# A change to a kernel

A Trainium2 kernel in Tile. Each change is traced through the code before it is run; then its result is given, and at the end why.

## The inputs

From the reference program:

~~~python
D_MODEL = 1024
BATCH = 1
SEQ = 1024
DEPTH = 2
HEAD_DIM = 64
EPS = 1e-6
SWA_Q_HEADS = 8
SWA_KV_HEADS = 2
SWA_GROUP = SWA_Q_HEADS // SWA_KV_HEADS
WINDOW = 128
BLOCK = 128
SWA_WIDTH = SWA_Q_HEADS * HEAD_DIM
KV_WIDTH = SWA_KV_HEADS * HEAD_DIM
SSM_WIDTH = D_MODEL // 2
SSM_GROUP_CH = 16
SSM_GROUPS = SSM_WIDTH // SSM_GROUP_CH
SSM_STATE = 64
DT_MIN = 0.001
DT_MAX = 0.1
EVEN_IN = SWA_WIDTH + 2 * KV_WIDTH + SSM_WIDTH
EVEN_MIX = SWA_WIDTH + SSM_WIDTH
SB_HEADS = D_MODEL // HEAD_DIM
SB_WIDTH = SB_HEADS * HEAD_DIM
SB_BLOCK = 128
D_FF = -(-8 * D_MODEL // (3 * 256)) * 256
N_EVEN = (DEPTH + 1) // 2
N_ODD = DEPTH // 2
kernel_name = "hybrid_swa_s5_stickbreaking_trunk"
_drawn_inputs = setup_inputs
def setup_inputs(seed: int = 0) -> dict:
    key = jax.random.key(seed)
    ks = jax.random.split(key, 26)
    E, O, L = N_EVEN, N_ODD, DEPTH
    G, N, P = SSM_GROUPS, SSM_STATE, SSM_GROUP_CH
    n = jnp.arange(N, dtype=jnp.float32)
    log_dt = jax.random.uniform(ks[13], (E, G), jnp.float32,
                                math.log(DT_MIN), math.log(DT_MAX))
    return {
        "x": _normal(ks[0], (BATCH, SEQ, D_MODEL), 1.0),
        "even_norm": _gain(ks[1], (E, D_MODEL)),
        "even_w_in": _normal(ks[2], (E, D_MODEL, EVEN_IN), D_MODEL ** -0.5),
        "q_norm": _gain(ks[3], (E, HEAD_DIM)),
        "k_norm": _gain(ks[4], (E, HEAD_DIM)),
        "sinks": _normal(ks[5], (E, SWA_Q_HEADS), 0.5),
        "ssm_a_re": -0.5 * jnp.exp(0.02 * jax.random.normal(ks[6], (E, G, N), jnp.float32)),
        "ssm_a_im": jnp.pi * n + 0.01 * jax.random.normal(ks[7], (E, G, N), jnp.float32),
        "ssm_b_re": _normal(ks[8], (E, G, N, P), (2 * P) ** -0.5),
        "ssm_b_im": _normal(ks[9], (E, G, N, P), (2 * P) ** -0.5),
        "ssm_c_re": _normal(ks[10], (E, G, P, N), N ** -0.5),
        "ssm_c_im": _normal(ks[11], (E, G, P, N), N ** -0.5),
        "ssm_d": _normal(ks[12], (E, SSM_WIDTH), 0.5),
        "ssm_log_dt": log_dt,
        "ssm_w_glu": _normal(ks[14], (E, SSM_WIDTH, SSM_WIDTH), SSM_WIDTH ** -0.5),
        "ssm_b_glu": _normal(ks[15], (E, SSM_WIDTH), 0.02),
        "even_w_out": _normal(ks[16], (E, EVEN_MIX, D_MODEL), EVEN_MIX ** -0.5),
        "odd_norm": _gain(ks[17], (O, D_MODEL)),
        "odd_w_in": _normal(ks[18], (O, D_MODEL, 3 * SB_WIDTH), D_MODEL ** -0.5),
        "odd_w_out": _normal(ks[19], (O, SB_WIDTH, D_MODEL), SB_WIDTH ** -0.5),
        "ffn_norm": _gain(ks[20], (L, D_MODEL)),
        "ffn_w_gate": _normal(ks[21], (L, D_MODEL, D_FF), D_MODEL ** -0.5),
        "ffn_w_up": _normal(ks[22], (L, D_MODEL, D_FF), D_MODEL ** -0.5),
        "ffn_w_down": _normal(ks[23], (L, D_FF, D_MODEL), D_FF ** -0.5),
    }
def setup_inputs(seed=0):
    import zlib
    import numpy as np
    out = dict(_drawn_inputs(seed))
    spreads = {}
    factors = {'even_norm': 8.0,
     'q_norm': 8.0,
     'k_norm': 8.0,
     'sinks': 200.0,
     'ssm_a_re': 200.0,
     'ssm_b_re': 3.165,
     'ssm_b_im': 3.225,
     'ssm_c_re': 3.173,
     'ssm_c_im': 3.136,
     'ssm_w_glu': 2.765,
     'ssm_b_glu': 29.208,
     'odd_norm': 4.589,
     'ffn_norm': 2.827}
    for name, (base, spread) in spreads.items():
        noise = np.random.default_rng([zlib.crc32(name.encode()), seed]).standard_normal(out[name].shape)
        drawn = base * np.exp(spread * noise) if base else spread * noise
        out[name] = __import__('jax').numpy.asarray(drawn.astype(out[name].dtype))
    for name, factor in factors.items():
        out[name] = (out[name] * factor).astype(out[name].dtype)
    return out
~~~

## The kernel

This version passes the check below. Parts that the changes do not touch are left out, as marked.

~~~python
import math
from contextlib import ExitStack
import numpy as np
import concourse.bass as bass
import concourse.tile as tile
from concourse import mybir
from concourse._compat import with_exitstack
from concourse.masks import make_identity
# ... lines 9 to 14 stand in the diff
PSUM = bass.MemoryType.PSUM
DRAM = bass.MemoryType.DRAM
P = 128
DM = 1024
L = 1024
KD = DM // P
NT = L // P
EPS = 1e-6
NEG = -1.0e30
HD = 64
NQH = 8
G = 32
NS = 64
PC = 16
CH = 8
SW = 512
DFF = 2816
NF = DFF // P
SBH = 16
TWO_PI = 2.0 * math.pi
CW1 = float(np.float32(6.28125))
CW2 = float(np.float32(np.float64(np.frombuffer(
    (np.frombuffer(np.float32(TWO_PI - 6.28125).tobytes(), np.uint32) & 0xFFFFF000).tobytes(),
    np.float32)[0])))
CW3 = float(np.float32(TWO_PI - CW1 - CW2))
RND = 12582912.0
TABLES = {
    AF.Exp: "natural_log_exp_and_others",
    AF.Ln: "natural_log_exp_and_others",
# ... lines 44 to 46 left out
    AF.Silu: "silu_and_others",
}
class Trunk:
    def __init__(self, ctx, tc, io):
        self.tc, self.nc, self.io = tc, tc.nc, io
        nc = self.nc
        self.cp = ctx.enter_context(tc.tile_pool(name="const", bufs=1, side="left"))
        self.rawp = ctx.enter_context(tc.tile_pool(name="raw", bufs=3, side="left"))
        self.wp = ctx.enter_context(tc.tile_pool(name="w", bufs=3, side="left"))
        self.smp = ctx.enter_context(tc.tile_pool(name="small", bufs=4, side="left"))
        self.dp = ctx.enter_context(tc.tile_pool(name="scratch", bufs=1, space=DRAM))
# ... lines 58 to 63 stand in the diff
        want = TABLES[func]
        nosync = mybir.DependencyInfo(mybir.DependencyClass.NoSync, mybir.DependencyReason.DATA)
        if want != self.act_set:
            load = nc.scalar.preload_act_table_set(want)
            for u in self.act_users:
                tc.add_manual_dep(load.ins, u, nosync, reason="table set in use")
            if self.act_load is not None:
                tc.add_manual_dep(load.ins, self.act_load, nosync, reason="table set order")
            self.act_set, self.act_load, self.act_users = want, load.ins.name, []
        i = nc.scalar.activation(out=out, in_=in_, func=func, **kw)
        tc.add_manual_dep(i.ins, self.act_load, nosync, reason="table set loaded")
        self.act_users.append(i.ins.name)
        return i
    def bcast(self, dst, src):
        self.nc.sync.dma_start(out=dst, in_=src.partition_broadcast(P))
    def split(self, src, hi, lo):
        self.nc.scalar.activation(out=hi, in_=src, func=AF.Copy)
        self.nc.vector.tensor_tensor(out=lo, in0=src, in1=hi.bitcast(F32), op=ALU.subtract)
    def weight(self, src, a, b, pool=None):
        raw = self.rawp.tile([P, a, b], F32, tag="raw", name="raw")
        self.nc.sync.dma_start(out=raw, in_=src)
        w = (pool or self.wp).tile([P, 2, a, b], F32R, tag="w8", name="w8")
# ... lines 86 to 112 stand in the diff
            hi, lo = dst(kh)
            self.split(ps, hi, lo)
    def mm3(self, out, ah, al, bh, bl, start, stop):
        nc = self.nc
        nc.tensor.matmul(out, ah, bh, start=start, stop=False)
        nc.tensor.matmul(out, ah, bl, start=False, stop=False)
        nc.tensor.matmul(out, al, bh, start=False, stop=stop)
    def s5_common(self, cp, tp, psp):
        nc, io = self.nc, self.io
        def small(name, *shape):
            return cp.tile([P, *shape], F32, name=name)
        V, A = nc.vector, nc.scalar
# ... lines 125 to 129 left out
        for t in range(9):
            nc.vector.memset(tau[:, t:t + 1], float(t))
        dt = small("dt", G)
        self.bcast(dt, io["ssm_log_dt"][0])
        self.act(out=dt, in_=dt, func=AF.Exp)
        arai = tp.tile([G, 2, 2, NS], F32, name="arai")
        for i, nm in enumerate(("ssm_a_re", "ssm_a_im")):
            for h in range(2):
                nc.sync.dma_start(out=arai[:, i, h], in_=io[nm][0])
        ps = psp.tile([P, 2, G], F32, tag="B", name="ps_a")
# ... lines 140 to 142 left out
        V.tensor_copy(out=ar, in_=ps[:, 0])
        V.tensor_copy(out=ai, in_=ps[:, 1])
# ... lines 145 to 147 left out
        kk, r = small("kk", G), small("rr", G)
        V.tensor_scalar(out=kk, in0=th, scalar1=1.0 / TWO_PI, scalar2=RND, op0=ALU.mult, op1=ALU.add)
        V.tensor_scalar(out=kk, in0=kk, scalar1=-RND, scalar2=None, op0=ALU.add)
        V.scalar_tensor_tensor(out=r, in0=kk, scalar=-CW1, in1=th, op0=ALU.mult, op1=ALU.add)
        V.scalar_tensor_tensor(out=r, in0=kk, scalar=-CW2, in1=r, op0=ALU.mult, op1=ALU.add)
        V.scalar_tensor_tensor(out=r, in0=kk, scalar=-CW3, in1=r, op0=ALU.mult, op1=ALU.add)
        V.tensor_scalar(out=r, in0=r, scalar1=3.1415925, scalar2=-3.1415925, op0=ALU.min, op1=ALU.max)
# ... lines 155 to 174 left out
        V.tensor_scalar(out=ur[:, :, 1], in0=kk, scalar1=-2.0, scalar2=1.0, op0=ALU.mult, op1=ALU.add)
# ... lines 176 to 188 left out
        V.tensor_copy(out=pr[:, 0], in_=ur[:, :, 8])
        V.tensor_scalar(out=pi[:, 0], in0=ui[:, :, 8], scalar1=sgn, scalar2=None, op0=ALU.mult)
# ... lines 191 to 196 left out
        V.reciprocal(out=den, in_=den)
        V.tensor_scalar(out=lm, in0=lr[:, :, 1], scalar1=-1.0, scalar2=None, op0=ALU.add)
# ... lines 199 to 206 left out
        V.tensor_scalar(out=wi, in0=wi, scalar1=sgn, scalar2=None, op0=ALU.mult)
        V.tensor_scalar(out=li, in0=li, scalar1=sgn, scalar2=None, op0=ALU.mult)
# ... lines 209 to 226 left out
        x0, xs = small("x0", G, PC), small("xs", G, PC)
# ... lines 228 to 233 left out
        V.tensor_scalar(out=c0[:, :, 1], in0=c0[:, :, 1], scalar1=-1.0, scalar2=None, op0=ALU.mult)
        V.tensor_copy(out=c1[:, :, 0], in_=c0[:, :, 1])
        V.tensor_copy(out=c1[:, :, 1], in_=c0[:, :, 0])
        for src, dst in ((c0, x0), (c1, xs)):
            ps = psp.tile([P, 4, P], F32, tag="B", name="ps_c")
# ... lines 239 to 251 left out
    def s5_eighth(self, e, S, ep, psp, ut):
        nc = self.nc
        V, A, TT = nc.vector, nc.scalar, nc.vector.tensor_tensor
# ... lines 255 to 265 left out
        ps = psp.tile([P, 4, P], F32, tag="B", name="ps_v")
# ... lines 267 to 269 left out
        A.activation(out=el[:, :, 0:128], in_=ps, func=AF.Copy)
        A.activation(out=el[:, :, 128:192], in_=ps[:, :, 0:64], func=AF.Copy)
# ... lines 272 to 275 left out
        ps = psp.tile([P, 4, P], F32, tag="B", name="ps_k")
# ... lines 277 to 279 left out
        kp = ep.tile([PC, 4, 240], F32, tag="kp", name="kp")
        nc.gpsimd.memset(kp[:, :, 0:112], 0.0)
        TT(out=kp[:, :, 112:128], in0=ps[:PC, :, 0:16], in1=S["d16"][:, gs], op=ALU.add)
        A.activation(out=kp[:, :, 128:240], in_=ps[:PC, :, 16:128], func=AF.Copy)
        tp = ep.tile([P, 4, P], F32, tag="tp", name="tp", bufs=2)
# ... lines 285 to 287 left out
        st = ep.tile([P, 4, P], F32, tag="st", name="st")
# ... lines 289 to 302 left out
        pe = psp.tile([P, 4, P], F32, tag="B", name="ps_e")
        pw = psp.tile([P, 4, P], F32, tag="B", name="ps_w")
# ... lines 305 to 315 left out
        for j in range(4):
            V.tensor_tensor_scan(out=gv[:, j], data0=S["mg"][:, g0 + j, 8:9].to_broadcast([P, P]),
                                 data1=sv[:, j], initial=0.0, op0=ALU.mult, op1=ALU.add)
        A.activation(out=gw[0:64], in_=gv[64:128], func=AF.Copy)
        A.activation(out=gw[64:128], in_=gv[0:64], func=AF.Copy)
        V.memset(hv[:, :, 0:1], 0.0)
        TT(out=sv, in0=gw, in1=st, op=ALU.mult)
        TT(out=gv, in0=gv, in1=ct, op=ALU.mult)
        TT(out=hv[:, :, 1:128], in0=gv[:, :, 0:127], in1=sv[:, :, 0:127], op=ALU.subtract)
        py = psp.tile([P, 4, P], F32, tag="Y", name="ps_y", bufs=2)
        for j in range(4):
            nc.tensor.matmul(py[:, j], ut[:, j], tp[:, j], start=True, stop=False)
# ... lines 328 to 330 left out
    def even(self, right):
        nc, io, tc = self.nc, self.io, self.tc
        V, A, TT = nc.vector, nc.scalar, nc.vector.tensor_tensor
        w_in = io["even_w_in"][0].rearrange("(k p) n -> p k n", p=P)
        es = ExitStack()
        def pool(name, bufs=1, side="left", **kw):
            return es.enter_context(tc.tile_pool(name=name, bufs=bufs, side=side, **kw))
        psp = pool("psE", 3, space=PSUM)
        cpool = pool("s5c")
        qp = pool("qkv")
        utp = pool("ut", 5)
        hs = ExitStack()
        hpool = hs.enter_context(tc.tile_pool(name="hnTE", bufs=1, side="right"))
        hh = hpool.tile([P, KD, L], F32R, name="hh")
        hl = hpool.tile([P, KD, L], F32R, name="hl")
        us = ExitStack()
        upool = us.enter_context(tc.tile_pool(name="uc", bufs=1, side="right"))
        uc = upool.tile([P, G, CH, PC], F32, name="uc")
        with tc.tile_pool(name="n0", bufs=2, side="left") as npool:
            gain = npool.tile([P, DM], F32, name="gain0", bufs=1)
            self.bcast(gain, io["even_norm"][0])
# ... lines 352 to 358 stand in the diff
            ps = [psp.tile([P, SW], F32, tag="A", name="ps_u") for _ in range(3)]
            ps.append(psp.tile([P, SW], F32, tag="Y", name="ps_u", bufs=2))
            for kp in range(4):
                w = self.weight(w_in[:, 2 * kp:2 * kp + 2, 768:1280], 2, SW)
                for kk in range(2):
                    k = 2 * kp + kk
                    for i in range(4):
                        ts_ = bass.DynSlice(s0 + i, P, step=CH)
                        self.mm3(ps[i], hh[:, k, ts_], hl[:, k, ts_], w[:, 0, kk], w[:, 1, kk], k == 0, k == KD - 1)
            for i in range(4):
                src = ps[i].rearrange("c (g p) -> c g p", p=PC)
                if i % 2:
                    V.tensor_copy(out=uc[:, :, s0 + i], in_=src)
                else:
                    A.activation(out=uc[:, :, s0 + i], in_=src, func=AF.Copy)
# ... lines 374 to 376 left out
        for q in range(4):
            ut = utp.tile([P, 8, P], F32, tag="ut", name="ut")
            for hlf in range(2):
                ps = psp.tile([P, 4, P], F32, tag="B", name="ps_ut")
# ... lines 381 to 384 left out
            uts.append(ut)
        us.close()
        with tc.tile_pool(name="s5t", bufs=1, side="right") as stp:
            S = self.s5_common(cpool, stp, psp)
        qT = qp.tile([P, 4, L], F32, name="qT")
        kT = qp.tile([P, L], F32, name="kT")
        vv = qp.tile([P, NT, P], F32, name="vv")
        gq = qp.tile([P, 1], F32, name="gq")
        gk = qp.tile([P, 1], F32, name="gk")
# ... lines 394 to 396 left out
        V.tensor_scalar(out=gq, in0=gq, scalar1=HD ** -0.5, scalar2=None, op0=ALU.mult)
# ... lines 398 to 407 left out
        def headnorm(ps, nh, out):
            sq = tp_.tile([P, nh * HD], F32, tag="sv" if nh == 8 else "sq2", name="sq")
            ss = self.smp.tile([P, nh], F32, tag=f"ss{nh}", name="ss")
# ... lines 411 to 421 left out
        def proj_q(t0):
            ps = [psp.tile([P, SW], F32, tag="A", name="ps_q") for _ in range(3)]
            ps.append(psp.tile([P, SW], F32, tag="Y", name="ps_q", bufs=2))
            for kp in range(4):
                w = self.weight(w_in[:, 2 * kp:2 * kp + 2, 0:512], 2, SW)
                for kk in range(2):
                    k = 2 * kp + kk
                    for i in range(4):
                        ts_ = slice((t0 + i) * P, (t0 + i + 1) * P)
                        self.mm3(ps[i], hh[:, k, ts_], hl[:, k, ts_], w[:, 0, kk], w[:, 1, kk], k == 0, k == KD - 1)
            for i in range(4):
# ... lines 433 to 435 left out
                pt = psp.tile([P, 4, P], F32, tag="B", name="ps_qT")
# ... lines 437 to 439 left out
        def proj_kv():
            w = [self.weight(w_in[:, 4 * i:4 * i + 4, 512:768], 4, 256) for i in range(2)]
            for t in range(NT):
                ps = psp.tile([P, 256], F32, tag="A", name="ps_kv")
                ts_ = slice(t * P, (t + 1) * P)
# ... lines 445 to 450 left out
                pt = psp.tile([P, P], F32, tag="B", name="ps_kT")
# ... lines 452 to 457 left out
        self.a16 = right.enter_context(tc.tile_pool(name="a16", bufs=4, side="right"))
        mixA = [self.a16.tile([P, 2, 4, 512], F32R, tag="a16", name="mixA") for _ in range(2)]
        def swa(n):
# ... lines 461 to 463 left out
            s_ = self.wp.tile([P, NQH, 2, P], F32, tag="w8", name="s_")
# ... lines 465 to 467 left out
                ps = [psp.tile([P, 2, 2, P], F32, tag="A", name="ps_s") for _ in range(2)]
# ... lines 469 to 490 left out
            po = psp.tile([P, 4, P], F32, tag="A", name="ps_o")
            for kv in range(2):
                for bi, kb in enumerate(range(lo_b, 2)):
                    pt = psp.tile([P, 4, P], F32, tag="B", name="ps_pT")
# ... lines 495 to 508 left out
            self.split(po, mx[:, 0, :, c0:c0 + P], mx[:, 1, :, c0:c0 + P])
        pys = []
        yTs = []
        for e in range(8):
            if e % 2 == 0:
                yg = self.rawp.tile([P, CH, 8, PC], F32, tag="raw", name="yg")
            q, hf = divmod(e, 2)
            pys.append(self.s5_eighth(e, S, ep, psp, uts[q][:, 4 * hf:4 * hf + 4]))
            swa(e)
            if hf:
# ... lines 519 to 521 left out
                yT = utp.tile([P, L], F32, tag="ut", name="yT")
                for b in range(2):
                    ps = psp.tile([P, 4, P], F32, tag="B", name="ps_yT")
# ... lines 525 to 527 left out
                yTs.append(yT)
        mixS = [self.a16.tile([P, 2, 4, 512], F32R, tag="a16", name="mixS") for _ in range(2)]
        bg = qp.tile([P, 4], F32, name="bg")
        nc.sync.dma_start(out=bg, in_=io["ssm_b_glu"][0].rearrange("(j p) -> p j", p=P))
        wg = io["ssm_w_glu"][0].rearrange("(k p) n -> p k n", p=P)
        for j in range(4):
            w = ep.tile([P, 4, P], F32, tag=("sv", "gv")[j % 2], name="wglu")
            nc.sync.dma_start(out=w, in_=wg[:, :, j * P:(j + 1) * P])
            for h in range(2):
                ps = psp.tile([P, 512], F32, tag="A", name="ps_g")
                for k in range(4):
                    nc.tensor.matmul(ps, w[:, k], yTs[k][:, h * 512:(h + 1) * 512], start=(k == 0), stop=(k == 3))
                sg = ep.tile([P, 512], F32, tag=("gw", "hv")[h], name="sg")
                self.act(out=sg, in_=ps, func=AF.Sigmoid, bias=bg[:, j:j + 1])
                TT(out=sg, in0=sg, in1=yTs[j][:, h * 512:(h + 1) * 512], op=ALU.mult)
# ... lines 543 to 617 stand in the diff
                    for j in range(2):
                        self.mm3(ps, hs[j][:, 0, ts_], hs[j][:, 1, ts_], w[j][:, 0, cc], w[j][:, 1, cc],
# ... lines 620 to 637 stand in the diff
        tmp = tp.tile([P, P], F32, tag="lt", name="cb")
        identb = cp.tile([P, P], BF16, name="identb")
        V.tensor_copy(out=identb, in_=self.ident)
        maskb = cp.tile([P, P], BF16, name="maskb")
        nc.gpsimd.memset(tmp, 0.0)
        nc.gpsimd.affine_select(out=tmp, in_=tmp, pattern=[[-1, P]], base=0, channel_multiplier=1,
                                compare_op=ALU.is_gt, fill=NEG)
# ... lines 645 to 674 stand in the diff
                    ts_ = slice((t % 4) * P, (t % 4 + 1) * P)
                    self.mm3(ps, hk[:, 0, k % 4, ts_], hk[:, 1, k % 4, ts_], w[k // 4][:, 0, k % 4],
# ... lines 677 to 684 stand in the diff
            qs = slice(i * P, (i + 1) * P)
            off = 0 if n != 640 else 128
            zt = psz.tile([P, 2, 512], F32, tag="Z", name="ps_z")
            lt = tp.tile([P, 2, 512], F32, tag="lt", name="lt")
            sp = tp.tile([P, 2, 512], F32, tag="sp", name="sp", bufs=5)
            def flat(t):
# ... lines 691 to 697 stand in the diff
                e = min(n, 512 - off)
                parts = [(heads[0], flat(zt)[:, 0:e], 0, e)]
                if n > e:
                    parts.append((heads[0], flat(zt)[:, e:n], e, n))
            for a_, b_, st in ((0, 0, True), (0, 1, False)):
                for h, z, k0, k1 in parts:
                    hs = slice(64 * h, 64 * h + 64)
                    nc.tensor.matmul(z, qd[hs, a_, qs], kd[hs, b_, k0:k1], start=st, stop=False)
            for h, z, k0, k1 in parts:
                if k1 == n:
                    nc.tensor.matmul(z[:, n - P - k0:n - k0], identb, maskb, start=False, stop=False,
                                     skip_group_check=True)
            for h, z, k0, k1 in parts:
                hs = slice(64 * h, 64 * h + 64)
                nc.tensor.matmul(z, qd[hs, 1, qs], kd[hs, 0, k0:k1], start=False, stop=True)
            z, l, s_ = cut(zt), cut(lt), cut(sp)
            A.activation(out=l, in_=z, func=AF.Abs)
            self.act(out=l, in_=l, func=AF.Exp, scale=-1.0)
            self.act(out=l, in_=l, func=AF.Ln, bias=1.0)
            V.scalar_tensor_tensor(out=s_, in0=z, scalar=0.0, in1=l, op0=ALU.max, op1=ALU.add)
            views = [sp[:, j, :n] for j in range(2)] if len(heads) == 2 else [s_]
            for v_ in views:
                V.tensor_tensor_scan(out=v_[:, ::-1], data0=ones.to_broadcast([P, n]), data1=v_[:, ::-1],
                                     initial=0.0, op0=ALU.mult, op1=ALU.add)
            TT(out=s_, in0=z, in1=s_, op=ALU.subtract)
            self.act(out=s_, in_=s_, func=AF.Exp)
            return views
        def combine(p, qp, h, w0, w1, v):
            po = psz.tile([P, 2, P], F32, tag="O", name="ps_O", bufs=1)
            jobs = []
            for kp in range(qp + 1):
                pt = psz.tile([P, 2, 2, P], F32, tag="T", name="ps_T", bufs=1)
                wt = tp.tile([P, 2, 2, 2, P], F32R, tag="wt", name="wt")
                last = kp == qp
                for kk in range(2):
                    kb = 2 * kp + kk
                    if not (last and kk):
                        nc.tensor.transpose(pt[:, kk, 0], w0[:, kb * P:(kb + 1) * P], self.ident)
                    nc.tensor.transpose(pt[:, kk, 1], w1[:, kb * P:(kb + 1) * P], self.ident)
                if last:
                    for kk in range(2):
                        self.split(pt[:, kk, kk:], wt[:, 0, kk, kk:], wt[:, 1, kk, kk:])
                else:
                    self.split(pt, wt[:, 0], wt[:, 1])
                for kk in range(2):
                    for s_ in range(2):
                        jobs.append((2 * kp + kk, kk if last else 0, wt[:, s_, kk]))
            jobs.append(jobs.pop(1))
# ... lines 746 to 789 stand in the diff
@with_exitstack
def trunk_kernel(ctx: ExitStack, tc: tile.TileContext, io, out):
    tr = Trunk(ctx, tc, io)
    right = ctx.enter_context(ExitStack())
    mixA, mixS = tr.even(right)
    def mixed_even(half, k):
        u = mixA[half] if k < 4 else mixS[half]
# ... lines 797 to 821 stand in the diff
    from concourse.bass_utils import run_bass_kernel_spmd
    nc = bacc.Bacc("TRN2", target_bir_lowering=False, num_devices=1)
    arrays, io = {}, {}
    for name in INPUTS:
        a = np.ascontiguousarray(inputs[name])
        arrays[f"in_{name}"] = a
        io[name] = nc.dram_tensor(f"in_{name}", a.shape, mybir.dt.from_np(a.dtype), kind="ExternalInput").ap()
    out = nc.dram_tensor("out_0", (1, L, DM), F32, kind="ExternalOutput").ap()
    with tile.TileContext(nc) as tc:
        trunk_kernel(tc, io, out)
    r = run_bass_kernel_spmd(nc, [arrays], core_ids=[0])
    return r.results[0]["out_0"]
~~~

## The check

Each version is built for the chip and then run in the instruction-level simulator with its race detector on. The run must end, and the outputs must be finite and agree with the reference within bounds. A version can fail by a data race, a semaphore race, a deadlock, NaN or inf, wrong values, a read of memory that it has not written, or a refusal by the build. The simulator fills memory that was never written with NaN and refuses most reads of bytes that still belong to an earlier tile. Tile gives a tile its slot at its first write; tiles of one tag take their slots in the order in which the code first writes them, while other ready work may be reordered; a deadlock over slots is found when the kernel is built. The race detector takes semaphore waits and drains, with what follows from them, as order. Queue order serves between TensorE's matmuls and transposes, except in the row-tile case below; on another engine it does not order a compute instruction's write after an earlier compute instruction's read, whatever the distance. It also counts as data races, when nothing orders them, two engines on one PSUM bank and 32-partition quadrant, reads included; two matmuls from different row tiles of one tiling mode into one bank and quadrant; and two Pool instructions in which different Q7 cores both read or both write the same 16 partitions, the cores being counted from each operand's start partition. A wait on an engine's compute instruction covers its earlier compute instructions. Most reads of SBUF or PSUM bytes last written under another tensor's name are refused, padding included.

## Change 1, to the kernel above

~~~diff
--- before.py
+++ after.py
@@ -9,6 +9,7 @@
 F32 = mybir.dt.float32
 F32R = mybir.dt.float32r
 BF16 = mybir.dt.bfloat16
+I32 = mybir.dt.int32
 AF = mybir.ActivationFunctionType
 ALU = mybir.AluOpType
 AX = mybir.AxisListType
@@ -58,6 +59,7 @@
         cp = self.cp
         self.ident = cp.tile([P, P], F32, name="ident")
         make_identity(nc, self.ident)
+        self.x = [None] * NT
         self.act_set, self.act_load, self.act_users = None, None, []
     def act(self, out, in_, func, **kw):
         nc, tc = self.nc, self.tc
@@ -86,27 +88,32 @@
         self.split(raw, w[:, 0], w[:, 1])
         return w
     def rstd(self, ss, n, scale):
-        nc = self.nc
+        V = self.nc.vector
         v = self.smp.tile([P, n], F32, tag=f"v{n}", name="v")
         y = self.smp.tile([P, n], F32, tag=f"y{n}", name="y")
         t = self.smp.tile([P, n], F32, tag=f"t{n}", name="t")
-        nc.vector.tensor_scalar(out=v, in0=ss, scalar1=scale, scalar2=EPS, op0=ALU.mult, op1=ALU.add)
-        self.act(out=t, in_=v, func=AF.Ln)
-        self.act(out=y, in_=t, func=AF.Exp, scale=-0.5)
-        nc.vector.tensor_tensor(out=t, in0=v, in1=y, op=ALU.mult)
-        nc.vector.tensor_tensor(out=t, in0=t, in1=y, op=ALU.mult)
-        nc.vector.tensor_scalar(out=t, in0=t, scalar1=-0.5, scalar2=1.5, op0=ALU.mult, op1=ALU.add)
-        nc.vector.tensor_tensor(out=y, in0=y, in1=t, op=ALU.mult)
+        V.tensor_scalar(out=v, in0=ss, scalar1=scale, scalar2=EPS, op0=ALU.mult, op1=ALU.add)
+        V.tensor_scalar(out=t.bitcast(I32), in0=v.bitcast(I32), scalar1=1, scalar2=None,
+                        op0=ALU.logical_shift_right)
+        V.tensor_scalar(out=y.bitcast(I32), in0=t.bitcast(I32), scalar1=-1.0, scalar2=float(0x5F3759DF),
+                        op0=ALU.mult, op1=ALU.add)
+        for _ in range(3):
+            if n == 1:
+                V.scalar_tensor_tensor(out=t, in0=v, scalar=y, in1=y, op0=ALU.mult, op1=ALU.mult)
+            else:
+                V.tensor_tensor(out=t, in0=v, in1=y, op=ALU.mult)
+                V.tensor_tensor(out=t, in0=t, in1=y, op=ALU.mult)
+            V.tensor_scalar(out=t, in0=t, scalar1=-0.5, scalar2=1.5, op0=ALU.mult, op1=ALU.add)
+            V.tensor_tensor(out=y, in0=y, in1=t, op=ALU.mult)
         return y
-    def norm_tile(self, xt, gain, tmp_pool, ps_pool, dst):
+    def norm_tile(self, xt, gain, xn, ps_tile, dst):
         nc = self.nc
-        xn = tmp_pool.tile([P, DM], F32, tag="xn", name="xn")
         ss = self.smp.tile([P, 1], F32, tag="ss", name="ss")
         nc.scalar.activation(out=xn, in_=xt, func=AF.Square, accum_out=ss)
         r = self.rstd(ss, 1, 1.0 / DM)
         nc.vector.scalar_tensor_tensor(out=xn, in0=xt, scalar=r, in1=gain, op0=ALU.mult, op1=ALU.mult)
         for kh in range(2):
-            ps = ps_pool.tile([P, 4, P], F32, tag="B", name="psT")
+            ps = ps_tile()
             for j in range(4):
                 k = kh * 4 + j
                 nc.tensor.transpose(ps[:, j], xn[:, k * P:(k + 1) * P], self.ident)
@@ -352,7 +359,8 @@
             for t in range(NT):
                 xt = npool.tile([P, DM], F32, tag="xt", name="xt")
                 nc.sync.dma_start(out=xt, in_=io["x"][0, t * P:(t + 1) * P, :])
-                self.norm_tile(xt, gain, npool, psp,
+                self.norm_tile(xt, gain, npool.tile([P, DM], F32, tag="xn", name="xn"),
+                               lambda: psp.tile([P, 4, P], F32, tag="B", name="psT"),
                                lambda kh: (hh[:, kh * 4:kh * 4 + 4, t * P:(t + 1) * P],
                                            hl[:, kh * 4:kh * 4 + 4, t * P:(t + 1) * P]))
         def proj_u(s0):
@@ -543,75 +551,80 @@
                 self.split(sg, mixS[h][:, 0, j], mixS[h][:, 1, j])
         es.close()
         return mixA, mixS
+    def open_x(self, ctx):
+        self.xp = ctx.enter_context(self.tc.tile_pool(name="x8", bufs=4, side="left"))
+    def load_x_half(self, half, src):
+        for j in range(2):
+            t = half * 4 + 2 * j
+            xt = self.xp.tile([P, 2, DM], F32, tag="x8", name="x8")
+            self.nc.sync.dma_start(out=xt, in_=src[t * P:(t + 2) * P, :].rearrange("(a p) d -> p a d", p=P))
+            self.x[t], self.x[t + 1] = xt[:, 0], xt[:, 1]
     def open_mlp(self):
         es = ExitStack()
         tc = self.tc
-        self.xp = es.enter_context(tc.tile_pool(name="x", bufs=1, side="left"))
         self.wb = es.enter_context(tc.tile_pool(name="wb", bufs=3, side="left"))
         self.hp = es.enter_context(tc.tile_pool(name="h", bufs=3, side="left"))
         self.tp = es.enter_context(tc.tile_pool(name="tmp", bufs=2, side="left"))
         self.psp = es.enter_context(tc.tile_pool(name="psM", bufs=4, space=PSUM))
         return es
-    def load_x(self, src):
-        self.x = [self.xp.tile([P, DM], F32, name=f"x{t}") for t in range(NT)]
-        for t in range(NT):
-            self.nc.sync.dma_start(out=self.x[t], in_=src[t * P:(t + 1) * P, :])
-    def out_proj(self, mixed, w_dram, gain_src):
+    def gain_tile(self, src):
+        gain = self.tp.tile([P, DM], F32, tag="gain", name="gain", bufs=1)
+        self.bcast(gain, src)
+        return gain
+    def out_proj_half(self, half, mixed, w_dram, cols):
         w_out = w_dram.rearrange("(k p) n -> p k n", p=P)
-        hn = []
-        gain = self.tp.tile([P, DM], F32, tag="gain", name="gain", bufs=1)
-        self.bcast(gain, gain_src)
-        for half in range(2):
-            for ci in range(2):
-                c = ci if half == 0 else 1 - ci
-                ps = [self.psp.tile([P, 512], F32, tag="AB"[ci], name="ps_wo") for _ in range(4)]
-                for kp in range(4):
-                    w = self.weight(w_out[:, 2 * kp:2 * kp + 2, c * 512:(c + 1) * 512], 2, 512)
-                    for kk in range(2):
-                        k = 2 * kp + kk
-                        mh, ml = mixed(half, k)
-                        for i in range(4):
-                            ts_ = slice(i * P, (i + 1) * P)
-                            self.mm3(ps[i], mh[:, ts_], ml[:, ts_], w[:, 0, kk], w[:, 1, kk], k == 0, k == KD - 1)
-                for i in range(4):
-                    xs = self.x[half * 4 + i][:, c * 512:(c + 1) * 512]
-                    self.nc.vector.tensor_tensor(out=xs, in0=xs, in1=ps[i], op=ALU.add)
-            hn.append(self.norm_half(half, gain))
-        return hn
-    def norm_half(self, half, gain):
-        u = [self.a16.tile([P, 2, 4, 512], F32R, tag="a16", name="hn") for _ in range(2)]
+        for ci, c in enumerate(cols):
+            ps = [self.psp.tile([P, 512], F32, tag="AB"[ci], name="ps_wo") for _ in range(4)]
+            for kp in range(4):
+                w = self.weight(w_out[:, 2 * kp:2 * kp + 2, c * 512:(c + 1) * 512], 2, 512)
+                for kk in range(2):
+                    k = 2 * kp + kk
+                    mh, ml = mixed(half, k)
+                    for i in range(4):
+                        ts_ = slice(i * P, (i + 1) * P)
+                        self.mm3(ps[i], mh[:, ts_], ml[:, ts_], w[:, 0, kk], w[:, 1, kk], k == 0, k == KD - 1)
+            for i in range(4):
+                xs = self.x[half * 4 + i][:, c * 512:(c + 1) * 512]
+                self.nc.vector.tensor_tensor(out=xs, in0=xs, in1=ps[i], op=ALU.add)
+    def new_hn(self):
+        return [self.a16.tile([P, 2, 4, 512], F32R, tag="a16", name="hn") for _ in range(2)]
+    def norm_half(self, half, gain, scratch=None, ps_tile=None):
+        u = self.new_hn()
+        scratch = scratch or (lambda: self.tp.tile([P, DM], F32, tag="xn", name="xn"))
+        ps_tile = ps_tile or (lambda: self.psp.tile([P, 4, P], F32, tag="B", name="psT"))
         for i in range(4):
-            self.norm_tile(self.x[half * 4 + i], gain, self.tp, self.psp,
+            self.norm_tile(self.x[half * 4 + i], gain, scratch(), ps_tile,
                            lambda kh: (u[kh][:, 0, :, i * P:(i + 1) * P], u[kh][:, 1, :, i * P:(i + 1) * P]))
         return u
-    def ffn(self, layer, hn, out=None):
+    def ffn(self, layer, hn, after_half):
         nc, io = self.nc, self.io
         wg = io["ffn_w_gate"][layer].rearrange("(k p) n -> p k n", p=P)
         wu = io["ffn_w_up"][layer].rearrange("(k p) n -> p k n", p=P)
         wd = io["ffn_w_down"][layer].rearrange("(f p) n -> p f n", p=P)
-        def gateup(f):
+        def load_gu(f):
             fs = slice(f * P, (f + 1) * P)
-            w = [self.weight(wg[:, :, fs], KD, P), self.weight(wu[:, :, fs], KD, P)]
-            h = self.hp.tile([P, 2, L], F32R, tag="h", name="h")
-            for half in range(2):
-                ps = []
-                for j in range(2):
-                    pt = self.psp.tile([P, 512], F32, tag="A", name="ps_gu")
-                    for k in range(KD):
-                        hk = hn[half][k // 4]
-                        self.mm3(pt, w[j][:, 0, k], w[j][:, 1, k], hk[:, 0, k % 4], hk[:, 1, k % 4],
-                                 k == 0, k == KD - 1)
-                    ps.append(pt)
-                cs = slice(half * 512, half * 512 + 512)
-                sg = self.tp.tile([P, 512], F32, tag="sg", name="sg")
-                self.act(out=sg, in_=ps[0], func=AF.Silu)
-                nc.vector.tensor_tensor(out=sg, in0=sg, in1=ps[1], op=ALU.mult)
-                self.split(sg, h[:, 0, cs], h[:, 1, cs])
-            return h
-        def down(c, hs):
-            w = [self.weight(wd[:, 2 * c + j].rearrange("p (a b) -> p a b", a=2), 2, 512, pool=self.wb)
-                 for j in range(2)]
-            for t in range(NT):
+            return [self.weight(wg[:, :, fs], KD, P), self.weight(wu[:, :, fs], KD, P)]
+        def new_h():
+            return self.hp.tile([P, 2, L], F32R, tag="h", name="h")
+        def gateup(w, h, half):
+            ps = []
+            for j in range(2):
+                pt = self.psp.tile([P, 512], F32, tag="A", name="ps_gu")
+                for k in range(KD):
+                    hk = hn[half][k // 4]
+                    self.mm3(pt, w[j][:, 0, k], w[j][:, 1, k], hk[:, 0, k % 4], hk[:, 1, k % 4],
+                             k == 0, k == KD - 1)
+                ps.append(pt)
+            cs = slice(half * 512, half * 512 + 512)
+            sg = self.tp.tile([P, 512], F32, tag="sg", name="sg")
+            self.act(out=sg, in_=ps[0], func=AF.Silu)
+            nc.vector.tensor_tensor(out=sg, in0=sg, in1=ps[1], op=ALU.mult)
+            self.split(sg, h[:, 0, cs], h[:, 1, cs])
+        def load_d(c):
+            return [self.weight(wd[:, 2 * c + j].rearrange("p (a b) -> p a b", a=2), 2, 512, pool=self.wb)
+                    for j in range(2)]
+        def down(w, hs, half):
+            for t in range(4 * half, 4 * half + 4):
                 ts_ = slice(t * P, (t + 1) * P)
                 for cc in range(2):
                     ps = self.psp.tile([P, 512], F32, tag="B", name="ps_d")
@@ -620,18 +633,38 @@
                                  j == 0, j == 1)
                     xs = self.x[t][:, cc * 512:(cc + 1) * 512]
                     nc.vector.tensor_tensor(out=xs, in0=xs, in1=ps, op=ALU.add)
-                if out is not None and c == NF // 2 - 1:
-                    nc.sync.dma_start(out=out[ts_, :], in_=self.x[t])
-        for c in range(NF // 2):
-            hs = [gateup(2 * c), gateup(2 * c + 1)]
-            down(c, hs)
-    def odd(self, hn, oT):
+        nch = NF // 2
+        for c in range(nch):
+            if 0 < c < nch - 1:
+                hs = []
+                for j in range(2):
+                    w, h = load_gu(2 * c + j), new_h()
+                    for half in range(2):
+                        gateup(w, h, half)
+                    hs.append(h)
+                w = load_d(c)
+                for half in range(2):
+                    down(w, hs, half)
+            else:
+                hs = [new_h(), new_h()]
+                for half in range(2):
+                    for j in range(2):
+                        gateup(load_gu(2 * c + j), hs[j], half)
+                    if half == 0 and c:
+                        wdn = load_d(c)
+                    if c:
+                        down(wdn, hs, half)
+                        after_half(half)
+                if not c:
+                    w = load_d(c)
+                    for half in range(2):
+                        down(w, hs, half)
+    def odd(self, hn, oT, late):
         nc, io, tc = self.nc, self.io, self.tc
         V, A, TT = nc.vector, nc.scalar, nc.vector.tensor_tensor
         w_in = io["odd_w_in"][0].rearrange("(k p) n -> p k n", p=P)
         es = ExitStack()
         cp = es.enter_context(tc.tile_pool(name="sbc", bufs=1, side="left"))
-        qkp = es.enter_context(tc.tile_pool(name="sbqk", bufs=2, side="left"))
         vp = es.enter_context(tc.tile_pool(name="sbv", bufs=3, side="left"))
         tp = es.enter_context(tc.tile_pool(name="sbt", bufs=2, side="left"))
         psz = es.enter_context(tc.tile_pool(name="psS", bufs=2, space=PSUM))
@@ -645,30 +678,36 @@
         V.tensor_copy(out=maskb, in_=tmp)
         ones = cp.tile([P, 1], F32, name="ones")
         nc.vector.memset(ones, 1.0)
-        def project_qk(p):
-            qk = []
-            for j in range(2):
-                w = self.weight(w_in[:, :, j * DM + p * P:j * DM + (p + 1) * P], KD, P)
-                d = qkp.tile([P, 2, L], F32R, tag=f"qk{j}", name="qk")
-                for half in range(2):
-                    ps = psz.tile([P, 512], F32, tag="J", name="ps_j")
-                    for k in range(KD):
-                        hk = hn[half][k // 4]
-                        self.mm3(ps, w[:, 0, k], w[:, 1, k], hk[:, 0, k % 4], hk[:, 1, k % 4], k == 0, k == KD - 1)
-                    cs = slice(half * 512, half * 512 + 512)
-                    if j == 0:
-                        A.activation(out=d[:, 0, cs], in_=ps, func=AF.Copy, scale=HD ** -0.5)
-                        V.scalar_tensor_tensor(out=d[:, 1, cs], in0=ps, scalar=HD ** -0.5,
-                                               in1=d[:, 0, cs].bitcast(F32), op0=ALU.mult, op1=ALU.subtract)
-                    else:
-                        self.split(ps, d[:, 0, cs], d[:, 1, cs])
-                qk.append(d)
-            return qk
-        def project_v(p2):
-            w = [self.weight(w_in[:, 4 * i:4 * i + 4, 2 * DM + p2 * 256:2 * DM + (p2 + 1) * 256], 4, 256)
-                 for i in range(2)]
-            vt = [vp.tile([P, NT, 2, 2, HD], F32R, tag="v", name="v") for _ in range(2)]
-            for t in range(NT):
+        qks, vts = {}, {}
+        def qk_pieces(p):
+            st = {}
+            def piece(j, half):
+                if (j, "w") not in st:
+                    st[j, "w"] = self.weight(w_in[:, :, j * DM + p * P:j * DM + (p + 1) * P], KD, P)
+                    st[j] = self.xp.tile([P, 2, L], F32R, tag="x8", name="qk")
+                    qks.setdefault(p, []).append(st[j])
+                w, d = st[j, "w"], st[j]
+                ps = psz.tile([P, 512], F32, tag="J", name="ps_j")
+                for k in range(KD):
+                    hk = hn[half][k // 4]
+                    self.mm3(ps, w[:, 0, k], w[:, 1, k], hk[:, 0, k % 4], hk[:, 1, k % 4], k == 0, k == KD - 1)
+                cs = slice(half * 512, half * 512 + 512)
+                if j == 0:
+                    A.activation(out=d[:, 0, cs], in_=ps, func=AF.Copy, scale=HD ** -0.5)
+                    V.scalar_tensor_tensor(out=d[:, 1, cs], in0=ps, scalar=HD ** -0.5,
+                                           in1=d[:, 0, cs].bitcast(F32), op0=ALU.mult, op1=ALU.subtract)
+                else:
+                    self.split(ps, d[:, 0, cs], d[:, 1, cs])
+            return [(5.2, lambda j=j, half=half: piece(j, half)) for j in range(2) for half in range(2)]
+        def v_pieces(p2):
+            st = {}
+            def piece(t):
+                if not st:
+                    st["w"] = [self.weight(w_in[:, 4 * i:4 * i + 4, 2 * DM + p2 * 256:2 * DM + (p2 + 1) * 256],
+                                           4, 256) for i in range(2)]
+                    st["v"] = [vp.tile([P, NT, 2, 2, HD], F32R, tag="v", name="v") for _ in range(2)]
+                    vts[2 * p2], vts[2 * p2 + 1] = st["v"]
+                w = st["w"]
                 ps = psz.tile([P, 256], F32, tag="J", name="ps_v")
                 for k in range(KD):
                     hk = hn[t // 4][k // 4]
@@ -677,8 +716,8 @@
                              w[k // 4][:, 1, k % 4], k == 0, k == KD - 1)
                 for i in range(2):
                     self.split(ps[:, i * 128:(i + 1) * 128].rearrange("p (h d) -> p h d", d=HD),
-                               vt[i][:, t, :, 0], vt[i][:, t, :, 1])
-            return vt
+                               st["v"][i][:, t, :, 0], st["v"][i][:, t, :, 1])
+            return [(2.7, lambda t=t: piece(t)) for t in range(NT)]
         def weights(i, heads, qk):
             qd, kd = qk
             n = P * (i + 1)
@@ -691,7 +730,6 @@
                 return t.rearrange("p a b -> p (a b)")[:, off:off + n]
             def cut(t):
                 return t[:, :, :n] if len(heads) == 2 else flat(t)
-            parts = []
             if len(heads) == 2:
                 parts = [(h, zt[:, j, :n], 0, n) for j, h in enumerate(heads)]
             else:
@@ -746,44 +784,65 @@
             for n_, (kb, q0, r) in enumerate(jobs):
                 nc.tensor.matmul(po[:, q0:], v[:, kb, h].rearrange("p s d -> p (s d)"), r[:, q0:],
                                  start=(n_ == 0), stop=(n_ == len(jobs) - 1), skip_group_check=True)
-            half = tp.tile([64, 2 * P], F32, tag="oh", name="oh", bufs=2)
-            ot = tp.tile([P, 2 * P], F32, tag="ot", name="ot", bufs=2)
+            half = tp.tile([64, 2 * P], F32, tag="oh", name="oh")
+            ot = tp.tile([P, 2 * P], F32, tag="ot", name="ot")
             hs = slice(64 * h, 64 * h + 64)
             A.activation(out=half, in_=po[64:128].rearrange("p a b -> p (a b)"), func=AF.Copy)
             TT(out=ot[hs], in0=half, in1=po[0:64].rearrange("p a b -> p (a b)"), op=ALU.add)
             nc.sync.dma_start(out=oT[p][hs, qp * 256:(qp + 1) * 256], in_=ot[hs])
-        def attend(p, qk, v):
-            for qp in range(2):
-                w0 = weights(2 * qp, (0, 1), qk)
-                w1 = weights(2 * qp + 1, (0, 1), qk)
-                for h in range(2):
-                    combine(p, qp, h, w0[h], w1[h], v)
-            for qp in range(2, 4):
-                for h in range(2):
-                    w0 = weights(2 * qp, (h,), qk)[0]
-                    w1 = weights(2 * qp + 1, (h,), qk)[0]
-                    combine(p, qp, h, w0, w1, v)
-        qk = project_qk(0)
-        vs = project_v(0)
+        fill = []
+        def take(us):
+            while fill and us > 0:
+                c, f = fill.pop(0)
+                f()
+                us -= c
+        first = [((0, (0, 1)),), ((1, (0, 1)),), ((2, (0, 1)),), ((3, (0, 1)),)]
+        second = [(i, (h,)) for qp in (2, 3) for h in range(2) for i in (2 * qp, 2 * qp + 1)]
+        plan = [u[0] for u in first] + second
+        def attend(p):
+            qk, v = qks[p], vts[p]
+            ready, todo, pending = {}, list(plan), []
+            total = sum(c for c, _ in fill)
+            cols = 9216.0
+            for n_, (i, heads) in enumerate(todo):
+                if p == 0 and n_ == 4:
+                    take(now)
+                ws = weights(i, heads, qk)
+                for h, w in zip(heads, ws):
+                    ready[i, h] = w
+                for args in pending:
+                    combine(*args)
+                pending = []
+                if i % 2:
+                    for h in heads:
+                        pending.append((p, i // 2, h, ready.pop((i - 1, h)), ready.pop((i, h)), v))
+                if p == 7 and n_ == 4:
+                    fill.extend(late(tp, psz))
+                    total = sum(c for c, _ in fill)
+                    cols = 9216.0 - 2560.0
+                take(total * P * (i + 1) * len(heads) / cols)
+            for args in pending:
+                combine(*args)
+            take(1e9)
+        q0, v0 = qk_pieces(0), v_pieces(0)
+        for c, f in [q0[0], q0[2]] + v0[:4]:
+            f()
+        fill.extend([q0[1], q0[3]] + v0[4:])
+        now = sum(c for c, _ in fill)
         for p in range(8):
-            nqk = nvs = None
-            attend(p, qk, vs[p % 2])
             if p + 1 < 8:
-                qk = project_qk(p + 1)
+                fill.extend(qk_pieces(p + 1))
                 if p % 2:
-                    vs = project_v((p + 1) // 2)
+                    fill.extend(v_pieces((p + 1) // 2))
+            attend(p)
         es.close()
-    def load_mixed(self, oT):
-        mix = {}
-        for half in range(2):
-            for kq in range(2):
-                u = self.a16.tile([P, 2, 4, 512], F32R, tag="a16", name="mixO")
-                for i in range(4):
-                    raw = self.rawp.tile([P, 512], F32, tag="raw", name="rawo")
-                    self.nc.sync.dma_start(out=raw, in_=oT[kq * 4 + i][:, half * 512:(half + 1) * 512])
-                    self.split(raw, u[:, 0, i], u[:, 1, i])
-                mix[half, kq] = u
-        return mix
+    def load_mixed(self, oT, half, ks=range(8)):
+        us = [self.a16.tile([P, 2, 4, 512], F32R, tag="a16", name="mixO") for _ in range(2)]
+        for k in ks:
+            raw = self.rawp.tile([P, 512], F32, tag="raw", name="rawo")
+            self.nc.sync.dma_start(out=raw, in_=oT[k][:, half * 512:(half + 1) * 512])
+            self.split(raw, us[k // 4][:, 0, k % 4], us[k // 4][:, 1, k % 4])
+        return lambda half, k: (us[k // 4][:, 0, k % 4], us[k // 4][:, 1, k % 4])
 INPUTS = ["x", "even_norm", "even_w_in", "q_norm", "k_norm", "sinks", "ssm_a_re", "ssm_a_im", "ssm_b_re",
           "ssm_b_im", "ssm_c_re", "ssm_c_im", "ssm_d", "ssm_log_dt", "ssm_w_glu", "ssm_b_glu", "even_w_out",
           "odd_norm", "odd_w_in", "odd_w_out", "ffn_norm", "ffn_w_gate", "ffn_w_up", "ffn_w_down"]
@@ -797,25 +856,65 @@
         return u[:, 0, k % 4], u[:, 1, k % 4]
     xs = tr.dp.tile([L, DM], F32, name="x_scratch")
     oT = tr.dp.tile([8, P, L], F32, name="o_scratch")
+    tr.open_x(ctx)
     ms = tr.open_mlp()
-    tr.load_x(io["x"][0])
-    hn = tr.out_proj(mixed_even, io["even_w_out"][0], io["ffn_norm"][0])
-    tr.ffn(0, hn)
-    gain = tr.tp.tile([P, DM], F32, tag="gain", name="gain", bufs=1)
-    tr.bcast(gain, io["odd_norm"][0])
-    hn = [tr.norm_half(h, gain) for h in range(2)]
-    for t in range(NT):
-        tr.nc.sync.dma_start(out=xs[t * P:(t + 1) * P, :], in_=tr.x[t])
+    for half in range(2):
+        tr.load_x_half(half, io["x"][0])
+    gain = tr.gain_tile(io["ffn_norm"][0])
+    hn = []
+    for half in range(2):
+        tr.out_proj_half(half, mixed_even, io["even_w_out"][0], (0, 1) if half == 0 else (1, 0))
+        hn.append(tr.norm_half(half, gain))
+    hn_odd = []
+    gain_odd = []
+    def after_ffn0(half):
+        if not gain_odd:
+            gain_odd.append(tr.gain_tile(io["odd_norm"][0]))
+        for t in range(4 * half, 4 * half + 4):
+            tr.nc.sync.dma_start(out=xs[t * P:(t + 1) * P, :], in_=tr.x[t])
+        hn_odd.append(tr.norm_half(half, gain_odd[0]))
+    tr.ffn(0, hn, after_ffn0)
     ms.close()
-    tr.odd(hn, oT)
+    w_o = io["odd_w_out"][0].rearrange("(k p) n -> p k n", p=P)
+    hn = []
+    def late(tp, psz):
+        tr.load_x_half(0, xs)
+        mixed = tr.load_mixed(oT, 0)
+        gain = tp.tile([P, DM], F32, tag="gain", name="gain", bufs=1)
+        tr.bcast(gain, io["ffn_norm"][1])
+        pieces = []
+        st = {}
+        def piece(cq, i):
+            cs = slice(cq * 256, (cq + 1) * 256)
+            if cq not in st:
+                st[cq] = [tr.weight(w_o[:, 4 * n:4 * n + 4, cs], 4, 256) for n in range(2)]
+            w = st[cq]
+            ps = psz.tile([P, 256], F32, tag="J", name="ps_wo")
+            ts_ = slice(i * P, (i + 1) * P)
+            for k in range(KD):
+                mh, ml = mixed(0, k)
+                tr.mm3(ps, mh[:, ts_], ml[:, ts_], w[k // 4][:, 0, k % 4], w[k // 4][:, 1, k % 4], k == 0, k == KD - 1)
+            x_ = tr.x[i][:, cs]
+            tr.nc.vector.tensor_tensor(out=x_, in0=x_, in1=ps, op=ALU.add)
+        for cq in range(4):
+            for i in range(4):
+                pieces.append((2.7, lambda cq=cq, i=i: piece(cq, i)))
+        def norm():
+            hn.append(tr.norm_half(0, gain, lambda: tp.tile([P, DM], F32, tag="lt", name="xn"),
+                                   lambda: psz.tile([P, 4, P], F32, tag="J", name="psT")))
+        pieces.append((5.0, norm))
+        return pieces
+    tr.odd(hn_odd, oT, late)
     ms = tr.open_mlp()
-    tr.load_x(xs)
-    mix = tr.load_mixed(oT)
-    def mixed_odd(half, k):
-        u = mix[half, k // 4]
-        return u[:, 0, k % 4], u[:, 1, k % 4]
-    hn = tr.out_proj(mixed_odd, io["odd_w_out"][0], io["ffn_norm"][1])
-    tr.ffn(1, hn, out=out[0])
+    tr.load_x_half(1, xs)
+    mixed = tr.load_mixed(oT, 1)
+    gain = tr.gain_tile(io["ffn_norm"][1])
+    tr.out_proj_half(1, mixed, io["odd_w_out"][0], (0, 1))
+    hn.append(tr.norm_half(1, gain))
+    def after_ffn1(half):
+        for t in range(4 * half, 4 * half + 4):
+            tr.nc.sync.dma_start(out=out[0, t * P:(t + 1) * P, :], in_=tr.x[t])
+    tr.ffn(1, hn, after_ffn1)
     ms.close()
 def kernel(**inputs):
     import concourse.bacc as bacc
~~~

### Trace

1. Hunks in order.
- An `I32` name and `self.x = [None] * NT` are added.
- `rstd` is rewritten: shift and magic constant on int32 bitcasts, then three Newton steps (tiles `v`, `y`, `t`).
- `norm_tile` takes its scratch tile and its PSUM factory from the caller.
- x moves to pool `x8`, 4 slots of [P,2,1024] F32.
- `out_proj` and `norm` are split by half; `ffn` gets `after_half` and runs chunks 0 and 10 half by half.
- In `odd`, pool `sbqk` goes, qk tiles take tag `x8`, and projections become pieces in `fill` (weights in `w8`, PSUM `J`).
- `attend` gets a plan, pending combines and `late`.
- `load_mixed` works per half (`a16`, `raw`).
- The driver adds `after_ffn0`, `late` (tags `gain`, `lt`, `J`) and `after_ffn1`.

2. `rstd`. For v=1.0 the bits are 0x3F800000 and the shift gives 0x1FC00000. The next line computes `t * -1.0 + float(0x5F3759DF)` in fp32, because the Trainium skill's Vector page says integer operands are converted and are exact only below 2^24. The rounding of tens of units in about 1.6e9 only perturbs the seed slightly. Three Newton steps from a 3.4% error reach fp32 accuracy. For n=1, `scalar=y` is [P,1] and gives v·y·y. Each tile is written before it is read. This part holds.

3. `ffn`, chunk 0: `hs` holds two `h` tiles of 3, and `gateup(load_gu(...))` uses two `w8` tiles and finishes with them. Middle chunk 5 has one `load_gu` pair per j, and both halves run at once. Chunk 10: half 0's gateup, then `wdn` (2 of 3 `wb` slots), `down`, `after_half(0)`. There `new_hn` needs two `a16` slots while all four hold `hn`. The last reader of `hn[0]` is chunk 10's half-0 gateup, already written before it, so two slots come free. Half 1 is the same. No cycle.

4. `x8`: four x tiles are live through ffn 0, then stored to `xs` and normed. qk(0) takes two slots, qk(1) two, and qk(2), built during `attend(1)`, waits on qk(0), whose readers come earlier. At p=7 `late` takes the two slots of p=6, and half 1 of x takes those of p=7 after `odd`. No cycle here either.

5. Does `late` read `oT` before p=7 has written it? It reads columns 0:512, which are qp 0 and 1. At `n_ == 4` the loop `for args in pending: combine(*args)` runs qp=1 before `fill.extend(late(tp, psz))`. The written range precedes the read, with a traced dependency.

6. `a16` at p=7: the last `hn_odd` readers are `qk_pieces(7)` and `v_pieces(3)`, drained by `take(1e9)` in `attend(6)` or earlier. mixO takes 2 slots and hn half 0 takes 2. Then mixO half 1 follows the release of the first mixO, and hn half 1 follows that of the second. Each releasing reader is written first.

7. `w8` at the start of `odd`. Pool `w` has `bufs=3`, and `weight` with no pool draws from it. The start-up is `for c, f in [q0[0], q0[2]] + v0[:4]: f()`, then `fill.extend([q0[1], q0[3]] + v0[4:])`.
- `q0[0]` is (j=0, half=0). It writes weight A, kept in `st[0, "w"]`.
- `q0[2]` is (j=1, half=0). It writes weight B, kept in `st[1, "w"]`.
- The first v piece writes C and D, kept in `st["w"]`.
Four tiles are wanted and there are three slots.

8. Which of A, B, C can be released before D's first write? A's last reader is `q0[1]`, B's is `q0[3]`, and C's is v piece t=7. All three are run from `fill`, after v pieces 0 to 3. A tile's release depends on all its accessors, so D waits for one of those pieces.

9. Can the scheduler pull `q0[1]` ahead, since A and `hn` are ready? Its output is `psz.tile([P, 512], F32, tag="J", name="ps_j")`. `psS` has `bufs=2` and `J` has no override. J tiles are first written in the order q0[0], q0[2], v0, v1, v2, v3, q0[1], q0[3]. Pieces q0[0] and q0[2] finish and free both slots. v0's matmuls k=0..3 use C (`w[k // 4]`, index 0), so v0 takes a slot, and v1 can take the other. Their k=4..7 matmuls need D, so neither can be evacuated. v2 has no J slot, and `q0[1]` comes after v2 and v3 in that tag.

10. The cycle: D waits for A, B or C. A waits for q0[1] (B for q0[3], C for v7). Those wait for J slots behind v2 and v3, v2 waits for v0 or v1 to release, and v0 and v1 wait for D. No reordering of ready work breaks it, since every edge is a slot or a data dependency. Earlier `w8` users of ffn 0 are all released by then, so they add no fourth slot.

11. Later rounds: fill order for p+1 is (0,0), (0,1), (1,0), (1,1), so one weight finishes before the next, and then v needs two. In `late`, each `cq` takes two and uses them in consecutive pieces. Those fit; only the p=0 start holds four at once.

12. Could another build refusal come first? PSUM in `odd` is Z 4 banks, O 1, T 1, J 2, which makes 8. The qk bytes are unchanged at 32 KiB, and `gain` adds 4 KiB in `sbt`. An SBUF total cannot be formed exactly, since the omitted lines hide some small tags. No illegal operand appears in the printed lines.

13. Weighing: the `w8`/`J` cycle is certain on every schedule and should be met when the build allocates slots. No data race or wrong value was found ahead of it. The forecast is a deadlock over slots at the start of `odd`.

Verdict before the run: it deadlocks (chance of passing: 4 in 100).

### Result

The version deadlocked.

~~~text
DeadlockException: Deadlock detected!
Tile w8_8919 (needed by I-8920, InstActivation from kernel.py::82) is waiting for a slot of tag 'w8' (without tag= or offset=, a tile's tag is its name) of pool 'w' (bufs=3); all of that tag's slots are held by w8_8848, w8_8881, w8_8914.
Tile raw_9858 (needed by I-9859, InstDMACopy from kernel.py::86) is waiting for a slot of tag 'raw' (without tag= or offset=, a tile's tag is its name) of pool 'raw' (bufs=3); all of that tag's slots are held by raw_8917, raw_9325, raw_9385.
Tile ps_v_8982 (needed by I-8983, InstMatmult from kernel.py::124) is waiting for a slot of tag 'J' of pool 'psS' (bufs=2); all of that tag's slots are held by ps_v_8924, ps_v_8953.
Tile ps_T_9471 (needed by I-9473, InstMatmult from kernel.py::773) is waiting for a slot of tag 'T' of pool 'psS' (bufs=1); all of that tag's slots are held by ps_T_9463.
Tile wt_9464 (needed by I-9469, InstActivation from kernel.py::82) is waiting for a slot of tag 'wt' (without tag= or offset=, a tile's tag is its name) of pool 'sbt' (bufs=2); all of that tag's slots are held by wt_9154, wt_9173.
If the tiles on a line above must be live at the same time, raise bufs= for their tag or give some of them another tag.
  line 929, in kernel: with tile.TileContext(nc) as tc:
~~~

## Trying a fix

Steps 7 to 10 found this fault: w8_8848, w8_8881 and w8_8914 are A, B and C, w8_8919 is D, and ps_v_8924 and ps_v_8953 fill J ahead of ps_v_8982. Running q0[1] before the v pieces releases A for D and keeps the other deferrals.

~~~diff
--- before.py
+++ after.py
@@ -826,7 +826,7 @@
             take(1e9)
         q0, v0 = qk_pieces(0), v_pieces(0)
-        for c, f in [q0[0], q0[2]] + v0[:4]:
+        for c, f in q0[:3] + v0[:4]:
             f()
-        fill.extend([q0[1], q0[3]] + v0[4:])
+        fill.extend([q0[3]] + v0[4:])
         now = sum(c for c, _ in fill)
         for p in range(8):
~~~

With q0[1] run second, A is released before D is wanted, so B, C and D fill the three w8 slots exactly. The deferred q0[3] and v pieces 4 to 7 need no fourth weight, and qk(1) comes after them. The v tiles, x8, a16 and sp counts also fit. The remaining risk is a numeric or simulator fault in the integer seed of rstd, or in the late pieces, that the deadlock hid; a pass is more likely. Chance of passing: 84 in 100.

The patched version passed the check.

The pass confirms the count: with `q0[1]` ahead of the v pieces, `w8` never needs a fourth slot. The patched version was not run on a chip. The patch cures the fault and adds no wait beyond the new order. It gives up one deferral, since `q0[1]` can no longer fill gaps in `attend(0)`. Giving pool `w` a fourth slot would take 8 KiB more per partition, untested here.

## Why change 1 failed

The deciding rule comes from the slot order stated under the check: tiles of one tag are first written in code order, so a tile holds its slot for good when its last reader needs a slot queued behind work that itself needs the waiting write, and no other slot of the waiting write's tag can come free. The passing kernel was protected because `project_qk` used each weight for both halves before it loaded the next, so the v pair met no unfinished weight.

On a chip. The build stops while the instructions are being ordered, so no program exists and nothing reaches a chip.

The trace in hindsight. The forecast was right, and steps 7 to 10 decided it: step 7 counted the tiles, step 8 found the late readers in `fill`, and step 9 showed why reordering could not reach `q0[1]`. Step 12 left the SBUF total open because of omitted lines. The patched version passes and its diff changes no pool, so space and the build rules are settled for the check. The conclusions of steps 3 to 6 and 11, that no other cycle or early read is there, hold with that pass as far as the simulator shows.

To carry over. When a projection is split into pieces that are interleaved, count the weight tiles still awaiting a later piece at each load against the tag's `bufs`. Where they fill it, check whether that later piece itself waits, through its PSUM tile, another slot or its data, for pieces that need the new weight.
